# A change to a kernel

A Trainium2 kernel in raw Bass. Each change is traced through the code before it is run; then its result is given, and at the end why.

## The inputs

From the reference program:

~~~python
D_MODEL = 1024
BATCH = 1
SEQ = 256
DEPTH = 2
N_MIXERS = 2
N_META = 16
D_FF = 2816
CONV_WIDTH = 3
HEAD_DIM = 64
V_DIM = 2 * HEAD_DIM
N_HEADS = D_MODEL // (2 * HEAD_DIM)
ROT_DIM = HEAD_DIM // 4
ROPE_THETA = 500000.0
Q_BLOCK = 128
FRONT_PAD = Q_BLOCK - N_META
N_CONV_LAYERS = (DEPTH + N_MIXERS - 1) // N_MIXERS
N_ATTN_LAYERS = DEPTH // N_MIXERS
NORM_EPS = 1e-6
SUBLN_EPS = 1e-5
NEG_INF = -1e30
DEPTH_2 = 1
HEAD_DIM_2 = 128
DSA_HEADS = 4
MOBA_HEADS = 4
IDX_HEADS = 8
IDX_DIM = 64
DSA_TOPK_MAX = 256
MOBA_BLOCK = 256
MOBA_TOPK = 3
D_FF_2 = -(-8 * D_MODEL // 768) * 256
ROPE_THETA_2 = 10000.0
EPS = 1e-6
NEG = -1e30
DSA_Q_BLOCK = 128
MOBA_Q_BLOCK = 32
DSA_W = DSA_HEADS * HEAD_DIM_2
MOBA_W = MOBA_HEADS * HEAD_DIM_2
IN_SIZES = (DSA_W, DSA_W, DSA_W, IDX_HEADS * IDX_DIM, IDX_DIM, IDX_HEADS,
            MOBA_W, MOBA_W, MOBA_W, D_MODEL, D_MODEL)
IN_W = sum(IN_SIZES)
N_MOD = 6
_drawn_inputs = setup_inputs
def setup_inputs(seed=0):
    out = dict(first_inputs(seed))
    for name, value in second_inputs(seed + 1).items():
        if name != "x":
            out[name + "_2"] = value
    return out
def setup_inputs(seed=0):
    import zlib
    import numpy as np
    out = dict(_drawn_inputs(seed))
    spreads = {}
    factors = {'attn_subln_g': 4.648,
     'ln_ffn2': 3.121,
     'b_mod_2': 3.16,
     'g_mix_norm_2': 8.0,
     'g_ffn_norm_2': 6.875,
     'g_q_dsa_2': 8.0,
     'g_k_dsa_2': 8.0,
     'g_q_moba_2': 8.0,
     'g_k_moba_2': 8.0}
    for name, (base, spread) in spreads.items():
        noise = np.random.default_rng([zlib.crc32(name.encode()), seed]).standard_normal(out[name].shape)
        drawn = base * np.exp(spread * noise) if base else spread * noise
        out[name] = __import__('jax').numpy.asarray(drawn.astype(out[name].dtype))
    for name, factor in factors.items():
        out[name] = (out[name] * factor).astype(out[name].dtype)
    return out
~~~

## The kernel

This version passes the check below. Parts that the changes do not touch are left out, as marked.

~~~python
import math
from contextlib import ExitStack
import numpy as np
import concourse.bass as bass
from concourse import mybir
F32, F32R, BF16 = mybir.dt.float32, mybir.dt.float32r, mybir.dt.bfloat16
ACT = mybir.ActivationFunctionType
ALU = mybir.AluOpType
AX = mybir.AxisListType
P = 128
D = 1024
KT = D // P
SEQ, META = 256, 16
# ... lines 14 to 16 left out
UNIT = 2048
RING = 4
GROUP = 4
# ... lines 20 to 22 left out
EPS, SUBLN_EPS = 1e-6, 1e-5
HEADS1, HEADS2, IDX_HEADS = 8, 4, 8
TOPK = min(256, SEQ // 4)
IDX_SCALE = (IDX_HEADS ** -0.5) * (64 ** -0.5)
MOD_UNITS = 24
MOD_PARTS = 4
MOD_PER = MOD_UNITS // MOD_PARTS
COPIED = 5
PITCH = 320
V_LN = 0
# ... lines 33 to 35 left out
V_GFFN = V_GMIX + 8
V_GQK = V_GFFN + 8
# ... lines 38 to 40 left out
V_ALL = V_LAM + 4
C_ONES, C_IDENT, C_ROT1, C_ROT2, C_ROTI, C_COS1, C_SIN1, C_MASK = 0, 128, 256, 384, 512, 640, 912, 1184
# ... lines 43 to 48 stand in the diff
        self.cols = SEQ + 2 if name == "gate_up" and plan["u"] > N_SHIFTED else tokens
        self.u0, self.t0 = plan["u"], plan["t"]
# ... lines 51 to 61 left out
        done = self.t0
# ... lines 63 to 68 stand in the diff
                last = n % 2 == 1
            if last:
                done += 8 if k_outer else GROUP
                plan["used"].append(("tile_done", done))
            else:
                plan["mid"] += 1
# ... lines 75 to 80 stand in the diff
def build(nc, w_units, mod_units, x_in, vectors, constants, tables2, out):
    ctx = ExitStack()
    with ctx:
        def sb(name, shape, dt=F32):
            return ctx.enter_context(nc.sbuf_tensor(name, shape, dt))
        def sem(name):
            return ctx.enter_context(nc.semaphore(name))
        plan = {"u": 0, "t": 0, "quad": False, "mid": 0, "used": [], "tails": 0, "after_tail": True}
        stages = {}
        def stage(name, key, units, tiles, tokens, k_outer, quad=False):
            stages[key] = Stage(plan, name, units, tiles, tokens, k_outer, quad,
                                tail=k_outer and key not in ("br_dsa", "br_moba"))
        for layer in range(2):
# ... lines 94 to 100 left out
            else:
                stage("qkv", "qkv", 12, 24, TOK, False, True)
# ... lines 103 to 109 stand in the diff
        stage("gate_up", ("up", 4), 22, 44, SEQ, False)
# ... lines 111 to 129 left out
        def at(name, offset, shape, dt=F32):
            return nc.alloc_sbuf_tensor_at(name, shape, dt, offset=arena_at + offset)
# ... lines 132 to 144 left out
        KB = 1024
        qkv2 = {n: at(n, i * 4 * KB, [P, 4, SEQ]) for i, n in enumerate(("q_a", "k_a"))}
        v_a = at("v_a", 8 * KB, [P, 2, HEADS2, P])
# ... lines 148 to 158 stand in the diff
        z_hi = at("z_hi", 16 * KB, [P, 8, SEQ], F32R)
        z_lo = at("z_lo", 24 * KB, [P, 8, SEQ], F32R)
        raw = sb("raw_weights", [P, RING, UNIT])
        w_hi = sb("w_hi", [P, RING, UNIT], F32R)
        w_lo = sb("w_lo", [P, RING, UNIT], F32R)
# ... lines 164 to 168 left out
        x_hi = nc.alloc_sbuf_tensor_at("x_hi", [P, KT, PITCH], F32R, offset=x_at)
        x_lo = nc.alloc_sbuf_tensor_at("x_lo", [P, KT, PITCH], F32R, offset=x_at + x_bytes)
# ... lines 171 to 189 left out
        vec = sb("vec", [P, V_ALL])
# ... lines 191 to 197 stand in the diff
        con = sb("con", [P, C_KEPT])
# ... lines 199 to 203 left out
        ones, ident, rot2, rot_i = (con[:, c * P:c * P + P] for c in range(4))
        rot1, cos1, sin1 = tab1[:, 0:P], tab1[:, P:P + TOK], tab1[:, P + TOK:P + 2 * TOK]
        ps = ctx.enter_context(nc.psum_tensor("ps", [P, 8, 512], F32))
        raw_loaded = [sem(f"raw_loaded{i}") for i in range(RING)]
# ... lines 208 to 210 left out
        S = {n: sem(n) for n in (
# ... lines 212 to 215 left out
            "silu_c_ready", "mod_first", "mod_used", "mod_psum", "mod_evicted", "lam_in", "lam_sums", "lam_exp",
# ... lines 217 to 222 stand in the diff
            def __init__(self):
                self.n = {}
            def up(self, name, k=1):
                self.n[name] = self.n.get(name, 0) + k
                return self.n[name]
# ... lines 228 to 234 stand in the diff
            return (st.t0 + 7) % 8
# ... lines 236 to 241 left out
        def _(sp):
            sp.dma_start(vec[:, :], vectors).then_inc(vectors_loaded, 16)
# ... lines 244 to 274 left out
        def _(pe):
# ... lines 276 to 284 left out
            def wait_bank(st, t, shift=0):
                n = st.evicted(t - (3 if st.quad else 7))
                if t < st.t0 + 8:
                    if st.after_tail:
                        return
# ... lines 290 to 297 stand in the diff
                    pe.wait_ge(S["lo_ready"], u + 1 + 4 * i)
                    for kk in range(4):
                        k = 4 * half + kk
                        hi_first = x_base is not None and k == 0 and st.u0 > 0
# ... lines 302 to 308 stand in the diff
                                hi_passes(ps[:, st.bank(t), 0:st.cols], u % RING, m * P, xs[0][:, 0, 0:st.cols])
                        if x_base is not None:
# ... lines 311 to 321 stand in the diff
                                    bank_busy(m)
# ... lines 323 to 329 left out
                    if half == 0:
                        ins.then_inc(S["weights_used"], 1)
# ... lines 332 to 456 left out
            def bank7_free():
                for name, n in (("v_stored", c.now("turned")), ("rotation_read", c.now("rotated")),
                                ("head_std", c.now("head_sums")), ("act_in_ready", I0["qkv"] + c.now("head_spread"))):
                    if n:
                        pe.wait_ge(S[name], n)
# ... lines 462 to 464 left out
                pe.wait_ge(S["tile_evicted"], qkv.evicted(qkv.t0 + GROUP * (V_GROUP[g] + 1)))
# ... lines 466 to 476 left out
                pe.wait_ge(S["tile_evicted"], qkv.evicted(qkv.t0 + GROUP * (QK_GROUP[g] + 1)))
# ... lines 478 to 511 left out
            def head_sums(squares, bank, columns=range(8), last=7):
                for n in columns:
                    ins = pe.matmul(ps[:, bank, n:n + 1], squares[:, n // 2, (n % 2) * P:(n % 2) * P + P], ones[:, 0:1],
                                    start=True, stop=True)
                if columns[-1] == last:
                    ins.then_inc(S["head_sums"], 1)
                    c.up("head_sums")
            def head_spread(heads, banks):
                pe.wait_ge(S["head_columns"], c.now("head_sums"))
                for h, bank in zip(heads, (b for b in banks for _ in range(2))):
                    for half in range(2):
                        n = 2 * h + half
                        ins = pe.matmul(ps[:, bank, (n % 4) * P:(n % 4) * P + P],
                                        head_col[:, 8 + n:9 + n].broadcast_to([P, P]), ident, start=True, stop=True)
                ins.then_inc(S["head_spread"], 1)
                c.up("head_spread")
# ... lines 528 to 576 left out
                pe.wait_ge(S["tile_evicted"], attn_out.evicted(attn_out.t0))
# ... lines 578 to 644 left out
            def small_group():
                u = w_in.u0
                pe.wait_ge(S["lo_ready"], u + 1)
                for k in range(KT):
# ... lines 649 to 656 left out
                    if 1 <= k < 7:
# ... lines 658 to 665 stand in the diff
                pe.wait_ge(S["tile_evicted"], w_in.evicted(w_in.t0 + GROUP))
                pe.matmul(ps[:, 3, 0:SEQ], rot_i, ki[:, :], start=True, stop=True)
# ... lines 668 to 674 stand in the diff
                c.up("rotated")
            def rotate_qi(r):
                pe.wait_ge(S["tile_evicted"], w_in.evicted(w_in.t0 + GROUP * 2))
                rotate(rot_i, qi, r)
            def idx_scores(r):
                qt, heads = ((0, range(8)), (1, range(4)), (1, range(4, 8)))[r]
                n = P * (qt + 1)
                pe.wait_ge(S["roped"], 3)
                if r:
                    pe.wait_ge(S["idx_relu"], r)
                for b, i in enumerate(heads):
                    rows = slice(64 * (i % 2), 64 * (i % 2) + 64)
                    col = b // 2 * n
# ... lines 688 to 716 stand in the diff
                for comp in range(2):
                    head = 2 * pair + comp
                    pe.matmul(ps[:, 4 + comp, 0:n], q[:, head, P * qt:P * qt + P], k[:, head, 0:n],
                              start=True, stop=False)
                    ins = pe.matmul(ps[:, 4 + comp, 0 if which == 0 else n - P:n], ident_b[:, :], bias,
                                    start=False, stop=True)
                ins.then_inc(S["scored"], 1)
                c.up("scored")
            def turn_p2(s):
                n = s % 2 + 1
                pe.wait_ge(S["weights_ready"], c.up("weights_ready"))
                pe.wait_ge(S["pT_ready"], c.now("p_turned"))
                for comp in range(2):
                    for kt in range(n):
                        col = (comp * n + kt) * P
                        ins = pe.transpose(ps[:, 6, col:col + P], pair_b[:, comp, kt * P:(kt + 1) * P], ident)
                ins.then_inc(S["p_turned"], 1)
                c.up("p_turned")
            def values2(s):
                which, pair, n = s // 4, s // 2 % 2, s % 2 + 1
                v = (v_a, v_b)[which]
                bank7_free()
                pe.wait_ge(S["v_stored"], 6 + 2 * which + n)
                pe.wait_ge(S["pT_ready"], 16 + s + 1)
                for comp in range(2):
                    for kt in range(n):
                        ins = pe.matmul(ps[:, 7, comp * P:comp * P + P], v[:, kt, 2 * pair + comp, :],
# ... lines 744 to 779 stand in the diff
                4: [lambda: scores2(6), lambda: turn_p2(5)], 5: [lambda: values2(5)],
# ... lines 781 to 790 left out
        def _(dve):
# ... lines 792 to 819 left out
            def low_half():
                low_piece(2 if quarters[0] % 2 == 0 else 1)
            def bcast(row, T, n=2):
                return row[:, 0:T].unsqueeze(1).broadcast_to([P, n, T])
# ... lines 824 to 832 left out
                dve.tensor_tensor(gate, ps[:, b:b + 2, 0:C], bcast(rstd, C), ALU.mult).then_inc(S["tile_evicted"], 2)
                dve.wait_ge(S["tile_done"], t + 4 + 8 * i)
                dve.tensor_tensor(up, ps[:, b + 2:b + 4, 0:C], bcast(rstd, C), ALU.mult).then_inc(S["tile_evicted"], 2)
                dve.wait_ge(S["tile_evicted"], st.evicted(t + 4) + 8 * i)
# ... lines 837 to 1008 left out
            def ln(layer, which):
                at_col = V_LN + 8 * (6 * layer + which)
# ... lines 1011 to 1016 stand in the diff
            dve.tensor_scalar(g_out[:, 48:49], vec[:, V_SUB:V_SUB + 1], 1.0 - LAMBDA_INIT, None, ALU.mult)
            dve.tensor_tensor(lam[:, 0:2], vec[:, V_LAM:V_LAM + 4:2], vec[:, V_LAM + 1:V_LAM + 4:2], ALU.mult)
            dve.wait_ge(h_loaded, 16)
            update_and_prepare(TOK, 0, None, ln(0, 0), None, False, stages["up", 0], update=False,
                               between={5: lambda: split_to(1)})
# ... lines 1022 to 1037 left out
            for g in range(6):
# ... lines 1039 to 1045 left out
                                          ALU.mult).then_inc(S["tile_evicted"], 2)
                    dve.wait_ge(S["tile_evicted"], conv.evicted(t + 4))
# ... lines 1048 to 1061 left out
                else:
# ... lines 1063 to 1069 left out
                                          ALU.mult).then_inc(S["tile_evicted"], 2)
                        dve.wait_ge(S["tile_evicted"], conv.evicted(t + 2 + 2 * q))
                        dve.tensor_tensor(dst[:, :, :], dst[:, :, :], f[:, k:k + 2, :], ALU.mult)\
                           .then_inc(S["act_in_ready"], 1)
                    for q, src in enumerate((pair_a, pair_b)):
                        k = 4 * (g - 4) + 2 * q
                        dve.wait_ge(S["a_hi_ready"], E0["conv_in"] + 2 * (g - 4) + q + 1)
                        dve.tensor_tensor(a_lo[:, k:k + 2, 0:TOK], src[:, :, :], a_hi[:, k:k + 2, 0:TOK].bitcast(F32),
                                          ALU.subtract).then_inc(S["a_ready"], 2)
# ... lines 1079 to 1087 left out
            qkv = stages["qkv"]
# ... lines 1089 to 1095 stand in the diff
                    if scaled:
                        ins = dve.tensor_tensor(dst[:, m:m + 2, :], ps[:, b:b + 2, 0:T], bcast(rstd, T), ALU.mult)
                    else:
# ... lines 1099 to 1111 stand in the diff
                col = small[:, s % 4, :]
                dve.wait_ge(S["probs_ready"], 2 * s + 2)
# ... lines 1114 to 1117 left out
            def combine(s):
                n = META + P * (s % 2 + 1)
                col = factors()
# ... lines 1121 to 1131 left out
                dve.tensor_tensor(turned, ps[:, bank, 0:TOK], sin1, ALU.mult).then_inc(S["rotation_read"], 1)
                dve.tensor_tensor(x, x, cos1, ALU.mult).then_inc(S["vec_chain"], 1)
# ... lines 1134 to 1136 left out
            def head_roots(first=0, last=7):
                dve.wait_ge(S["head_std"], c.up("head_std"))
                dve.reciprocal(head_col[:, 8 + first:9 + last], head_col[:, first:last + 1]).then_inc(S["head_columns"], 1)
# ... lines 1140 to 1261 left out
                dve.tensor_tensor(x, x, cos, ALU.mult).then_inc(S["vec_chain"], 1)
                dve.wait_ge(S["rotation_read"], c.up("rotation_read"))
                dve.wait_ge(S["vec_chain"], c.up("vec_chain"))
                dve.tensor_tensor(x, x, dst, ALU.add).then_inc(S["roped"], 1)
# ... lines 1266 to 1280 left out
            def take_best(qt, times):
                x = score[:, qt, 0:P * (qt + 1)]
                for _ in range(times):
                    chain(dve.max(top8[:, :], x))
                    chain(dve.match_replace(x, top8[:, :], x, TAKEN))
            def select(qt):
                n = P * (qt + 1)
                x = score[:, qt, 0:n]
# ... lines 1289 to 1302 stand in the diff
                dve.wait_ge(S["p_turned"], c.now("p_turned"))
# ... lines 1304 to 1306 left out
                ins.then_inc(S["weights_ready"], 1)
# ... lines 1308 to 1330 stand in the diff
            dve.wait_ge(S["tile_done"], w_in.t0 + 4)
            dve.tensor_copy(ki[:, :], ps[:, 0, 0:SEQ])
            dve.tensor_copy(wi_T[:, :], ps[:, 1, 0:SEQ]).then_inc(S["tile_evicted"], 4)
            dve.wait_ge(S["tile_evicted"], w_in.evicted(w_in.t0 + 4))
# ... lines 1335 to 1340 stand in the diff
            low_half()
# ... lines 1342 to 1348 stand in the diff
            low_half()
# ... lines 1350 to 1391 stand in the diff
            peak2(4)
# ... lines 1393 to 1418 left out
                                  ALU.mult).then_inc(S["tile_evicted"], 2)
# ... lines 1420 to 1426 left out
                                      ALU.mult).then_inc(S["tile_evicted"], 2)
                if 1 <= n < 5:
                    m = 2 * (n - 1)
                    dve.wait_ge(S["tile_evicted"], moba.evicted(moba.t0 + m + 2))
# ... lines 1431 to 1449 left out
        def _(act):
# ... lines 1451 to 1477 left out
                act.wait_ge(S["tile_evicted"], st.evicted(t + 2) + 8 * i)
# ... lines 1479 to 1579 left out
            def soften(n, scale):
                s = c.now("scored")
                c.up("scored")
                col = small[:, s % 4, :]
                act.wait_ge(S["max_ready"], s + 1)
                if s:
# ... lines 1586 to 1594 stand in the diff
                act.activation(pT1[:, 0:w, :], ps[:, 6, 0:w * P].rearrange("p (w n) -> p w n", w=w), ACT.Copy)\
                   .then_inc(S["pT_ready"], 1)
            def store_o(s):
                head, cols = s // 2, slice(P * (s % 2), P * (s % 2) + P)
                act.wait_ge(S["pv_done"], s + 1)
                act.activation(o1[:, head, cols], ps[:, 6, 3 * P:4 * P], ACT.Copy).then_inc(S["o_evicted"], 1)
                if s == 8:
                    act.wait_ge(S["head_sums"], 1)
                act.activation(f[:, head % 4, cols], ps[:, 6, 3 * P:4 * P], ACT.Square).then_inc(S["head_sq"], 1)
# ... lines 1604 to 1619 left out
            def split():
                split_to(nxt[0] + 1)
# ... lines 1622 to 1694 left out
# ... lines 1695 to 1708 stand in the diff
                    act.wait_ge(S["idx_used"], 1)
# ... lines 1710 to 1720 stand in the diff
                act.activation(pT2[:, 0:w, :], ps[:, 6, 0:w * P].rearrange("p (w n) -> p w n", w=w), ACT.Copy)\
                   .then_inc(S["pT_ready"], 1)
            def store_o2(s):
                head = 4 * (s // 4) + 2 * (s // 2 % 2)
                cols = slice(P * (s % 2), P * (s % 2) + P)
                act.wait_ge(S["pv_done"], 16 + s + 1)
                act.activation(f[:, head:head + 2, cols], ps[:, 7, 0:2 * P].rearrange("p (a n) -> p a n", a=2), ACT.Copy)\
                   .then_inc(S["o_evicted"], 1)
            def branch_hi(which):
                heads = slice(4 * which, 4 * which + 4)
                act.wait_ge(S["o_evicted"], 16 + 4 * which + 4)
# ... lines 1732 to 1751 stand in the diff
# ... lines 1752 to 1755 left out
            store_p2(1)
# ... lines 1757 to 1774 stand in the diff
            exps2(5)
# ... lines 1776 to 1789 left out
# ... lines 1790 to 1796 stand in the diff
            split_to(end_of(dsa) + 3)
            split_to(end_of(moba) + 3)
            for m in range(0, 8, 2):
                act.wait_ge(S["act_in_ready"], I0["br"] + m // 2 + 1)
                act.activation(z_hi[:, m:m + 2, :], gates[:, m:m + 2, :], ACT.Copy).then_inc(S["a_hi_ready"], 1)
            up4 = stages["up", 4]
            act.wait_ge(S["mod_evicted"], MOD_PARTS)
# ... lines 1804 to 1829 left out
        half = dim // 2
        inv = (f32(theta) ** (-np.arange(0, dim, 2, dtype=f32) / f32(dim))).astype(f32)
        ang = (np.arange(tokens, dtype=f32)[None, :] * inv[:, None]).astype(f32)
        cos, sin = np.ones((P, tokens), f32), np.zeros((P, tokens), f32)
# ... lines 1834 to 1902 left out
~~~

## The check

Each version is built for the chip and then run in the instruction-level simulator with its race detector on. The run must end, and the outputs must be finite and agree with the reference within bounds. A version can fail by a data race, a semaphore race, a deadlock, NaN or inf, wrong values, a read of memory that it has not written, or a refusal by the build. The simulator fills memory that was never written with NaN and refuses most reads of bytes that still belong to an earlier tile.

## Change 1, to the kernel above

~~~diff
--- before.py
+++ after.py
@@ -43,6 +43,7 @@
 C_ALL = C_MASK + TOK
 C_KEPT = 4 * P
 N_SHIFTED = 190
+FIRST_ROW, ROW_GROUPS = 3, 6
 class Stage:
     def __init__(self, plan, name, units, tiles, tokens, k_outer, quad_banks=False, tail=False):
         self.name, self.units, self.tiles, self.T = name, units, tiles, tokens
@@ -63,6 +64,13 @@
         for n in range(units):
             if k_outer:
                 last = n == units - 1
+            elif name == "w_in" and FIRST_ROW <= n < FIRST_ROW + 2 * ROW_GROUPS:
+                if (n - FIRST_ROW) % 2 == 1:
+                    plan["used"].append(("rows_done", n - FIRST_ROW + 1))
+                else:
+                    plan["mid"] += 1
+                    plan["used"].append(("weights_used", plan["mid"]))
+                continue
             elif name == "w_in":
                 last = n % 2 == 0
             else:
@@ -75,6 +83,10 @@
                 plan["used"].append(("weights_used", plan["mid"]))
     def evicted(self, t):
         return t - self.e_shift
+    def tile(self, g):
+        if self.name != "w_in":
+            return self.t0 + GROUP * g
+        return self.t0 + GROUP * (g + 1 if g == 0 else g + 1 - ROW_GROUPS)
     def bank(self, t):
         first = 2 * GROUP if self.name == "w_in" else GROUP
         return (t - self.t0) % 4 if self.quad and t >= self.t0 + first else t % 8
@@ -103,7 +115,7 @@
                 stage("proj", "attn_out", 4, 8, SEQ, True)
                 stage("gate_up", ("up", 3), 22, 44, SEQ, False)
                 stage("down", ("down", 3), 11, 8, SEQ, True)
-        stage("w_in", "w_in", 23, 48, SEQ, False, True)
+        stage("w_in", "w_in", 23, 24, SEQ, False, True)
         stage("proj", "br_dsa", 2, 8, SEQ, True)
         stage("proj", "br_moba", 2, 8, SEQ, True)
         stage("proj", "w_out", 4, 8, SEQ, True)
@@ -148,11 +160,14 @@
         qkv2["q_b"] = at("q_b", 16 * KB, [P, 4, SEQ])
         qkv2["k_b"] = at("k_b", 20 * KB, [P, 4, SEQ])
         v_b = at("v_b", 24 * KB, [P, 2, HEADS2, P])
-        v2_T = at("v2_T", 12 * KB, [P, 4, SEQ])
+        row_k = at("row_k", 12 * KB, [P, 2, HEADS2, P])
         qi = at("qi", 28 * KB, [P, 4, SEQ])
         gates = at("gates", 32 * KB, [P, 16, SEQ])
+        row_tab = at("row_tab", 40 * KB, [P, 4, 2, 2, P])
         work1 = at("work1", 48 * KB, [P, 4, SEQ])
         work2 = at("work2", 52 * KB, [P, 4, SEQ])
+        row_parts = at("row_parts", 48 * KB, [P, 2, HEADS2, P])
+        row_out = at("row_out", 52 * KB, [P, 2, HEADS2, P])
         tab = at("tab", 56 * KB, [P, 4, SEQ])
         o2_hi = at("o2_hi", 0, [P, 8, SEQ], F32R)
         o2_lo = at("o2_lo", 8 * KB, [P, 8, SEQ], F32R)
@@ -191,7 +206,9 @@
         g_out = sb("g_out", [P, 49])
         gain2 = sb("gain2", [P, 16])
         silu_c = sb("silu_c", [P, KT])
-        eps = sb("eps", [P, 3])
+        eps = sb("eps", [P, 4])
+        q_col = sb("q_col", [P, 2, 8])
+        row_sum = sb("row_sum", [P, 8])
         small = sb("small", [P, 4, 8])
         lam = sb("lam", [P, 8])
         head_col = sb("head_col", [P, 16])
@@ -217,6 +234,8 @@
             "turned", "v_stored", "rotated", "rotation_read", "normed_heads", "roped", "qk_ready",
             "head_sq", "head_sums", "head_std",
             "scored", "max_ready", "probs_ready", "weights_ready", "p_turned", "pT_ready", "pv_done", "o_evicted",
+            "rows_done", "row_sums", "row_scaled", "row_products", "row_roped", "rows_turned", "rows_stored",
+            "tab_scaled", "tab_turned", "tab_stored",
             "idx_scored", "idx_relu", "idx_used", "sel_ready", "gate_ready",
             "vec_chain")}
         class Count:
@@ -228,7 +247,8 @@
             def now(self, name):
                 return self.n.get(name, 0)
         QK_GROUP, V_GROUP = (0, 2, 3, 5), (1, 4)
-        V_GROUP2 = (1, 4)
+        ROW_BANKS = ((0, 1), (2, 3))
+        ROW_V, ROW_QK = (0, 3), (1, 2, 4, 5)
         def end_of(st):
             return st.u0 + st.units
         def side_bank(st):
@@ -290,8 +310,19 @@
                     if st.first_fresh:
                         n = st.evicted(st.t0)
                 elif st.name == "w_in" and t < st.t0 + 3 * GROUP:
-                    n = st.evicted(st.t0 + GROUP)
+                    m = t - st.t0 - 2 * GROUP
+                    rows_free(ROW_GROUPS - 2 + m // 2, m % 2)
+                    return
                 pe.wait_ge(S["tile_evicted"], n + shift)
+            def rows_free(j, qt):
+                if j in ROW_V:
+                    pe.wait_ge(S["v_stored"], 6 + 2 * ROW_V.index(j) + qt + 1)
+                    return
+                n = ROW_QK.index(j)
+                if n % 2 == 0:
+                    pe.wait_ge(S["row_products"], 2 * n + qt + 1)
+                else:
+                    pe.wait_ge(S["row_scaled"], n - 1 + qt + 1)
             def group(st, g, xs, i=0, x_base=None, bank_busy=None, between=None):
                 for half in range(2):
                     u = st.u0 + 2 * g + half + (1 if st.name == "w_in" else 0)
@@ -302,7 +333,7 @@
                         if hi_first:
                             pe.wait_ge(S["x_hi_ready"], x_base + 1)
                             for m in range(GROUP):
-                                t = st.t0 + GROUP * g + m + (4 if st.name == "w_in" else 0)
+                                t = st.tile(g) + m
                                 wait_bank(st, t, 8 * i)
                                 if bank_busy is not None:
                                     bank_busy(m)
@@ -311,11 +342,11 @@
                             pe.wait_ge(S["x_ready"], x_base + k + 1)
                         if hi_first:
                             for m in range(GROUP):
-                                t = st.t0 + GROUP * g + m + (4 if st.name == "w_in" else 0)
+                                t = st.tile(g) + m
                                 pe.matmul(ps[:, st.bank(t), 0:st.cols], w_hi[:, u % RING, m * P:m * P + P],
                                           xs[1][:, 0, 0:st.cols], start=False, stop=False)
                         for m in range(0 if not hi_first else GROUP, GROUP):
-                            t = st.t0 + GROUP * g + m + (4 if st.name == "w_in" else 0)
+                            t = st.tile(g) + m
                             if k == 0:
                                 wait_bank(st, t, 8 * i)
                                 if bank_busy is not None:
@@ -658,8 +689,8 @@
                         mod_sums(3, 2, range(2 * k - 2, 2 * k))
             def bank7_free():
                 for name, n in (("v_stored", c.now("turned")), ("rotation_read", c.now("rotated")),
-                                ("head_std", c.now("head_sums")), ("normed_heads", c.now("head_spread") - 4),
-                                ("o_evicted", c.now("pv_done"))):
+                                ("head_std", c.now("head_sums")), ("tab_stored", c.now("tab_turned")),
+                                ("rows_stored", c.now("rows_turned")), ("o_evicted", c.now("pv_done"))):
                     if n:
                         pe.wait_ge(S[name], n)
             def key_and_weights():
@@ -668,7 +699,8 @@
                 for qt in range(2):
                     ins = pe.transpose(ps[:, 3, SEQ + qt * P:SEQ + (qt + 1) * P], wi_T[:, qt * P:(qt + 1) * P], ident)
                 ins.then_inc(S["rotated"], 1)
-                c.up("rotated")
+                ki_rotated.append(c.up("rotated"))
+            ki_rotated = []
             def rotate(matrix, src, r):
                 bank7_free()
                 pe.matmul(ps[:, 7, :], matrix, src[:, 2 * r:2 * r + 2, :], start=True, stop=True).then_inc(S["rotated"], 1)
@@ -688,29 +720,55 @@
                     ins = pe.matmul(ps[:, 4 + i % 2, col:col + n],
                                     qi[rows, i // 2, P * qt:P * qt + P], ki[rows, 0:n], start=True, stop=True)
                 ins.then_inc(S["idx_scored"], 1)
-            def turn_v(g, kt):
+            def turn_tab(n):
                 bank7_free()
-                pe.wait_ge(S["tile_evicted"], w_in.evicted(w_in.t0 + GROUP * (V_GROUP2[g] + 2)))
-                for m in range(4):
-                    ins = pe.transpose(ps[:, 7, m * P:(m + 1) * P], v2_T[:, m, kt * P:(kt + 1) * P], ident)
-                ins.then_inc(S["turned"], 1)
-                c.up("turned")
-            def qk_sums():
+                pe.wait_ge(S["tab_scaled"], n + 1)
+                for comp in range(2):
+                    for qt in range(2):
+                        at_col = (2 * comp + qt) * P
+                        ins = pe.transpose(ps[:, 7, at_col:at_col + P], gates[:, 2 * n + comp, qt * P:(qt + 1) * P], ident)
+                ins.then_inc(S["tab_turned"], 1)
+                c.up("tab_turned")
+            def turn_rows(n, qt):
                 bank7_free()
-                pe.wait_ge(S["head_sq"], c.up("head_sq"))
-                head_sums(f[:, 4:8, :], 7)
-            def qk_spread(r):
-                bank7_free()
-                head_spread((2 * r, 2 * r + 1), (7,))
-            def qk_rotate(name, r):
-                pe.wait_ge(S["normed_heads"], c.now("head_spread") - 4 - 1 + r)
-                rotate(rot2, qkv2[name], r)
+                pe.wait_ge(S["row_roped"], 2 * n + qt + 1)
+                for m in range(HEADS2):
+                    ins = pe.transpose(ps[:, 7, m * P:(m + 1) * P], row_out[:, qt, m, :], ident)
+                ins.then_inc(S["rows_turned"], 1)
+                c.up("rows_turned")
+            def rows(j, between):
+                for half in range(2):
+                    u = w_in.u0 + FIRST_ROW + 2 * j + half
+                    pe.wait_ge(S["lo_ready"], u + 1)
+                    for kk in range(4):
+                        k = 4 * half + kk
+                        wh, wl = (w[:, u % RING, 4 * P * kk:4 * P * (kk + 1)] for w in (w_hi, w_lo))
+                        for qt in range(2):
+                            if k == 0 and j == 0:
+                                pe.wait_ge(S["tile_evicted"], w_in.evicted(w_in.t0 + GROUP))
+                            elif k == 0 and j == 1 and qt == 0:
+                                pe.wait_ge(S["mod_evicted"], MOD_PARTS)
+                            elif k == 0 and j == 1:
+                                pe.wait_ge(S["rotation_read"], ki_rotated[0])
+                            elif k == 0:
+                                rows_free(j - 2, qt)
+                            dst = ps[:, ROW_BANKS[j % 2][qt], :]
+                            xh, xl = (x[:, k, qt * P:(qt + 1) * P] for x in (x_hi, x_lo))
+                            pe.matmul(dst, xh, wh, start=k == 0, stop=False)
+                            pe.matmul(dst, xl, wh, start=False, stop=False)
+                            ins = pe.matmul(dst, xh, wl, start=False, stop=k == KT - 1)
+                            if k == KT - 1:
+                                ins.then_inc(S["rows_done"], 1)
+                        for job in between.get(k, ()):
+                            job()
+                        if k == 3:
+                            ins.then_inc(S["weights_used"], 1)
             def scores2(s):
                 which, pair, qt = s // 4, s // 2 % 2, s % 2
                 q, k = (qkv2["q_a"], qkv2["k_a"]) if which == 0 else (qkv2["q_b"], qkv2["k_b"])
                 n = P * (qt + 1)
                 bias = sel[:, qt, 0:n] if which == 0 else mask[:, TOK - P:TOK]
-                pe.wait_ge(S["roped"], 7 if which == 0 else 11)
+                pe.wait_ge(S["rows_stored"], 4 if which == 0 else 8)
                 pe.wait_ge(S["sel_ready"], 2)
                 pe.wait_ge(S["idx_relu"], 3)
                 pe.wait_ge(S["probs_ready"], 2 * c.now("scored"))
@@ -744,36 +802,24 @@
                                         pT2[:, comp * n + kt, :], start=kt == 0, stop=kt == n - 1)
                 ins.then_inc(S["pv_done"], 1)
                 c.up("pv_done")
-            def qk_jobs(name):
-                return {0: [lambda: qk_sums()], 2: [lambda: qk_spread(0)], 3: [lambda: qk_spread(1)],
-                        4: [lambda: qk_rotate(name, 0)], 5: [lambda: qk_rotate(name, 1)]}
             small_group()
             xs = (x_hi, x_lo)
             group(w_in, 0, xs, between={1: [lambda: key_and_weights()]})
-            def first_banks(m):
-                if m == 2:
-                    pe.wait_ge(S["mod_evicted"], 4)
-                if m == 3:
-                    pe.wait_ge(S["rotation_read"], c.now("rotated"))
-            group(w_in, 1, xs, bank_busy=first_banks, between={
-                0: [lambda: rotate_qi(0)], 1: [lambda: rotate_qi(1)],
-                3: [lambda: idx_scores(0)], 6: [lambda: idx_scores(1)]})
-            group(w_in, 2, xs, between={
-                0: [lambda: turn_v(0, 0)], 1: [lambda: turn_v(0, 1)], 2: [lambda: idx_scores(2)]})
-            group(w_in, 3, xs, between=qk_jobs("q_a"))
-            group(w_in, 4, xs, between=qk_jobs("k_a"))
-            group(w_in, 5, xs, between={
-                0: [lambda: turn_v(1, 0)], 1: [lambda: turn_v(1, 1)],
-                2: [lambda: scores2(0)],
-                4: [lambda: scores2(1), lambda: turn_p2(0)], 5: [lambda: values2(0)],
-                6: [lambda: scores2(2), lambda: turn_p2(1)], 7: [lambda: values2(1)]})
-            group(w_in, 6, xs, between={
-                0: [lambda: scores2(3), lambda: turn_p2(2)],
-                1: [lambda: values2(2), lambda: qk_sums()],
-                2: [lambda: turn_p2(3)],
-                3: [lambda: values2(3), lambda: qk_spread(0)], 4: [lambda: qk_spread(1)],
-                5: [lambda: qk_rotate("q_b", 0)], 6: [lambda: qk_rotate("q_b", 1)]})
-            group(w_in, 7, xs, between=qk_jobs("k_b"))
+            rows(0, {
+                0: [lambda: rotate_qi(0)], 1: [lambda: rotate_qi(1)], 2: [lambda: turn_tab(0)],
+                3: [lambda: idx_scores(0)], 4: [lambda: turn_tab(1)], 6: [lambda: idx_scores(1)]})
+            rows(1, {0: [lambda: turn_tab(2)], 1: [lambda: turn_tab(3)], 2: [lambda: idx_scores(2)]})
+            rows(2, {4: [lambda: turn_rows(0, 0)], 6: [lambda: turn_rows(0, 1)]})
+            rows(3, {6: [lambda: turn_rows(1, 0)], 7: [lambda: turn_rows(1, 1)]})
+            rows(4, {
+                1: [lambda: scores2(0)],
+                3: [lambda: scores2(1), lambda: turn_p2(0)], 4: [lambda: values2(0)],
+                5: [lambda: scores2(2), lambda: turn_p2(1)], 6: [lambda: values2(1)],
+                7: [lambda: scores2(3), lambda: turn_p2(2)]})
+            rows(5, {
+                0: [lambda: values2(2)], 1: [lambda: turn_p2(3)], 2: [lambda: values2(3)],
+                4: [lambda: turn_rows(2, 0)], 6: [lambda: turn_rows(2, 1)]})
+            group(w_in, 7, xs, between={5: [lambda: turn_rows(3, 0)], 7: [lambda: turn_rows(3, 1)]})
             group(w_in, 8, xs, between={
                 0: [lambda: scores2(4)],
                 2: [lambda: scores2(5), lambda: turn_p2(4)], 3: [lambda: values2(4)],
@@ -1011,6 +1057,7 @@
                 return vec[:, at_col:at_col + 8]
             dve.memset(eps[:, 0:1], EPS)
             dve.memset(eps[:, 1:2], SUBLN_EPS)
+            dve.memset(eps[:, 3:4], P * EPS)
             dve.wait_ge(vectors_loaded, 16)
             for n in range(4):
                 dve.tensor_scalar(g_out[:, 8 * n:8 * n + 8], ln(n // 2, 1 + 4 * (n % 2)), 0.5, None, ALU.mult)
@@ -1089,7 +1136,7 @@
             tail(stages["down", 2], g_out[:, 16:24], qkv, ln(1, 2))
             before_evictions(qkv, part=2)
             def evict4(st, g, dst, T, scaled):
-                t = st.t0 + GROUP * g + (4 if st.name == "w_in" else 0)
+                t = st.tile(g)
                 for m in (0, 2):
                     b = st.bank(t + m)
                     dve.wait_ge(S["tile_done"], t + m + 2)
@@ -1099,13 +1146,17 @@
                         ins = dve.tensor_copy(dst[:, m:m + 2, :], ps[:, b:b + 2, 0:T])
                     ins.then_inc(S["tile_evicted"], 2)
                 dve.wait_ge(S["tile_evicted"], st.evicted(t + 4))
-            def maxima(n, scale):
+            def maxima(n, scale, by=None):
                 s = c.now("scored")
                 c.up("scored")
                 col = small[:, s % 4, :]
                 dve.wait_ge(S["scored"], s + 1)
                 chain(dve.tensor_reduce(col[:, 0:2], ps[:, 4:6, 0:n], AX.X, ALU.max))
-                dve.tensor_scalar(col[:, 2:4], col[:, 0:2], -scale, None, ALU.mult).then_inc(S["max_ready"], 1)
+                if by is None:
+                    ins = dve.tensor_scalar(col[:, 2:4], col[:, 0:2], -scale, None, ALU.mult)
+                else:
+                    ins = dve.scalar_tensor_tensor(col[:, 2:4], col[:, 0:2], -1.0, by, ALU.mult, ALU.mult)
+                ins.then_inc(S["max_ready"], 1)
             def factors():
                 s = c.now("weights_ready")
                 c.up("weights_ready")
@@ -1289,14 +1340,40 @@
                 chain(dve.tensor_scalar(x, x, TAKEN / 2, NEG, ALU.is_gt, ALU.mult))
                 dve.tensor_tensor(sel[:, qt, 0:n], x, mask[:, META + P - P * qt:META + P - P * qt + n],
                                   ALU.add).then_inc(S["sel_ready"], 1)
-            def qk_norm(n, name, r):
-                x = qkv2[name][:, 2 * r:2 * r + 2, :].rearrange("p a n -> p (a n)")
-                dve.wait_ge(S["head_spread"], c.up("head_spread"))
-                dve.scalar_tensor_tensor(x, x, vec[:, V_GQK + n:V_GQK + n + 1], ps[:, 7, :], ALU.mult, ALU.mult)\
-                   .then_inc(S["normed_heads"], 1)
-                dve.wait_ge(S["normed_heads"], c.up("normed_heads"))
+            def scale_tables():
+                for n in range(4):
+                    dve.tensor_scalar(gates[:, 2 * n:2 * n + 2, :], tab[:, 0:2, :], vec[:, V_GQK + n:V_GQK + n + 1], None,
+                                      ALU.mult).then_inc(S["tab_scaled"], 1)
+            def row_roots(n):
+                dve.wait_ge(S["head_std"], c.up("head_std"))
+                dst = q_col[:, n // 2, :] if n % 2 == 0 else head_col[:, 8:16]
+                dve.reciprocal(dst, head_col[:, 0:8]).then_inc(S["head_columns"], 1)
+            def row_rope(n, qt):
+                if n % 2 == 0:
+                    j = ROW_QK[n]
+                    src = ps[:, ROW_BANKS[j % 2][qt], :].rearrange("p (a n) -> p a n", a=HEADS2)
+                    dve.wait_ge(S["row_sums"], 2 * n + qt + 1)
+                else:
+                    src = row_k[:, qt, :, :]
+                    dve.wait_ge(S["row_scaled"], n - 1 + qt + 1)
+                dve.wait_ge(S["tab_stored"], 4)
+                if n or qt:
+                    dve.wait_ge(S["row_roped"], 2 * n + qt)
+                straight, crossed, dst = row_parts[:, 0, :, :], row_parts[:, 1, :, :], row_out[:, qt, :, :]
+                cos, sin = (bcast(row_tab[:, n, comp, qt, :], P, HEADS2) for comp in range(2))
+                dve.tensor_tensor(straight, src, cos, ALU.mult).then_inc(S["vec_chain"], 1)
+                dve.tensor_tensor(crossed, src, sin, ALU.mult).then_inc(S["row_products"], 1)
+                dve.wait_ge(S["vec_chain"], c.up("vec_chain"))
+                dve.wait_ge(S["row_products"], c.up("row_products"))
+                if n:
+                    dve.wait_ge(S["rows_turned"], 2 * n - 2 + qt + 1)
+                half = P // 2
+                dve.tensor_tensor(dst[:, :, 0:half], straight[:, :, 0:half], crossed[:, :, half:P], ALU.subtract)
+                dve.tensor_tensor(dst[:, :, half:P], straight[:, :, half:P], crossed[:, :, 0:half], ALU.add)\
+                   .then_inc(S["row_roped"], 1)
             def peak2(s):
-                maxima(P * (s % 2 + 1), P ** -0.5)
+                first = 4 * (s % 2) + 2 * (s // 2 % 2)
+                maxima(P * (s % 2 + 1), None, q_col[:, s // 4, first:first + 2])
             def normalise(s):
                 n = P * (s % 2 + 1)
                 col = factors()
@@ -1308,23 +1385,6 @@
                 c.up("p_turned")
             def store(g, dst):
                 evict4(w_in, g, dst[:, :, :], SEQ, False)
-            def qk_jobs(n, name, best=0):
-                low_half()
-                low_half()
-                if best:
-                    take_best(1, 1)
-                head_roots()
-                low_half()
-                if best > 1:
-                    take_best(1, 1)
-                qk_norm(n, name, 0)
-                if best > 2:
-                    take_best(1, 1)
-                qk_norm(n, name, 1)
-                if best > 3:
-                    take_best(1, best - 3)
-                rotation(work1, 0, qkv2[name], 0)
-                rotation(work1, 0, qkv2[name], 1)
             u0 = w_in.u0
             split_to(u0 + 4)
             mod_evict(3, 2)
@@ -1335,6 +1395,7 @@
             split_to(u0 + 5)
             dve.wait_ge(tables_loaded, 16)
             rotation(work1[:, 0, :], 1, ki[:, :])
+            scale_tables()
             split_to(u0 + 6)
             store(0, qi)
             rotation(work1, 1, qi, 0)
@@ -1342,7 +1403,6 @@
             rotation(work1, 1, qi, 1)
             low_half()
             idx_add(0)
-            store(1, v2_T)
             low_half()
             low_half()
             idx_add(1)
@@ -1350,42 +1410,53 @@
             low_half()
             idx_add(2)
             take_best(0, TOPK // 8 - 3)
-            store(2, qkv2["q_a"])
-            low_half()
-            qk_jobs(0, "q_a", 4)
-            store(3, qkv2["k_a"])
-            low_half()
-            qk_jobs(1, "k_a", TOPK // 8 - 4)
-            dve.wait_ge(S["turned"], 8)
-            store(4, v2_T)
+            row_rope(0, 0)
+            low_half()
+            row_rope(0, 1)
+            low_half()
+            row_roots(0)
             take_best(0, 3)
+            low_half()
+            low_half()
+            take_best(1, 1)
+            low_half()
+            take_best(1, 2)
+            row_roots(1)
+            low_half()
+            take_best(1, 2)
+            row_rope(1, 0)
+            low_half()
+            row_rope(1, 1)
+            low_half()
+            take_best(1, 3)
             for qt in range(2):
                 select(qt)
-            low_half()
-            low_half()
-            low_half()
             peak2(0)
+            low_half()
             normalise(0)
             peak2(1)
             low_half()
             normalise(1)
             peak2(2)
             low_half()
-            store(5, qkv2["q_b"])
             normalise(2)
             peak2(3)
             low_half()
             normalise(3)
-            head_roots()
-            low_half()
-            qk_norm(2, "q_b", 0)
-            qk_norm(2, "q_b", 1)
-            rotation(work1, 0, qkv2["q_b"], 0)
-            rotation(work1, 0, qkv2["q_b"], 1)
-            store(6, qkv2["k_b"])
-            low_half()
-            low_half()
-            qk_jobs(3, "k_b")
+            row_rope(2, 0)
+            low_half()
+            row_rope(2, 1)
+            row_roots(2)
+            low_half()
+            low_half()
+            low_half()
+            low_half()
+            row_roots(3)
+            low_half()
+            row_rope(3, 0)
+            low_half()
+            row_rope(3, 1)
+            low_half()
             store(7, gates[:, 0:4, :])
             low_half()
             low_half()
@@ -1586,9 +1657,9 @@
                     act.wait_ge(S["weights_ready"], s)
                 for comp in range(2):
                     act.activation(pair_a[:, comp, 0:n], ps[:, 4 + comp, 0:n], ACT.Exp, bias=col[:, 2 + comp:3 + comp],
-                                   scale=scale, accum_out=col[:, 4 + comp:5 + comp]).then_inc(S["probs_ready"], 1)
+                                   scale=scale[comp], accum_out=col[:, 4 + comp:5 + comp]).then_inc(S["probs_ready"], 1)
             def exps(s):
-                soften(META + P * (s % 2 + 1), 64 ** -0.5)
+                soften(META + P * (s % 2 + 1), (64 ** -0.5, 64 ** -0.5))
             def store_p(s):
                 w = s % 2 + 2
                 act.wait_ge(S["p_turned"], c.up("p_turned"))
@@ -1695,14 +1766,37 @@
             before_evictions(up3, side_bank(up3))
             gate_up(3)
             tail(stages["down", 3], w_in, None, full=True)
-            def qk_squares(group, name):
-                act.wait_ge(S["tile_evicted"], w_in.evicted(w_in.t0 + GROUP * (group + 2)))
-                act.activation(f[:, 4:8, 0:SEQ], qkv2[name][:, :, :], ACT.Square).then_inc(S["head_sq"], 1)
-            def qk_std(n):
-                act.wait_ge(S["head_sums"], 3 + n + 1)
+            def row_squares(n, qt):
+                j = ROW_QK[n]
+                act.wait_ge(S["rows_done"], 2 * j + qt + 1)
+                for m in range(HEADS2):
+                    ins = act.activation(f[:, 4 + m, qt * P:(qt + 1) * P], ps[:, ROW_BANKS[j % 2][qt], m * P:(m + 1) * P], ACT.Square,
+                                         accum_out=row_sum[:, 4 * qt + m:4 * qt + m + 1])
+                ins.then_inc(S["row_sums"], 1)
+            def row_std(n):
+                act.wait_ge(S["row_sums"], 2 * n + 2)
                 act.wait_ge(S["head_columns"], 3 + n)
-                act.activation(head_col[:, 0:8], ps[:, 7, 0:8], ACT.Sqrt,
-                               bias=eps[:, 0:1], scale=1.0 / P).then_inc(S["head_std"], 1)
+                bias, scale = (eps[:, 3:4], 1.0) if n % 2 == 0 else (eps[:, 0:1], 1.0 / P)
+                act.activation(head_col[:, 0:8], row_sum[:, :], ACT.Sqrt, bias=bias, scale=scale)\
+                   .then_inc(S["head_std"], 1)
+            def row_scale(n, qt):
+                j = ROW_QK[n]
+                act.wait_ge(S["head_columns"], 3 + n + 1)
+                if n == 3:
+                    act.wait_ge(S["row_products"], 4)
+                for m in range(HEADS2):
+                    ins = act.activation(row_k[:, qt, m, :], ps[:, ROW_BANKS[j % 2][qt], m * P:(m + 1) * P], ACT.Identity,
+                                         scale=head_col[:, 8 + 4 * qt + m:9 + 4 * qt + m])
+                ins.then_inc(S["row_scaled"], 1)
+            def store_rows(n, qt):
+                dst = qkv2[("q_a", "k_a", "q_b", "k_b")[n]]
+                act.wait_ge(S["rows_turned"], 2 * n + qt + 1)
+                act.activation(dst[:, :, qt * P:(qt + 1) * P], ps[:, 7, :].rearrange("p (a n) -> p a n", a=HEADS2),
+                               ACT.Copy).then_inc(S["rows_stored"], 1)
+            def store_tab(n):
+                act.wait_ge(S["tab_turned"], n + 1)
+                act.activation(row_tab[:, n, :, :, :], ps[:, 7, :].rearrange("p (a b n) -> p a b n", a=2, b=2),
+                               ACT.Copy).then_inc(S["tab_stored"], 1)
             def relu(r):
                 act.wait_ge(S["idx_scored"], r + 1)
                 if r == 2:
@@ -1710,11 +1804,14 @@
                 dst = (work1, work2)[r % 2][:, :, :].rearrange("p (b a) n -> p b (a n)", b=2)
                 act.activation(dst, ps[:, 4:6, :], ACT.Relu).then_inc(S["idx_relu"], 1)
             def store_v2(n):
-                act.wait_ge(S["turned"], 6 + n + 1)
-                act.activation((v_a, v_b)[n // 2][:, n % 2, :, :], ps[:, 7, :].rearrange("p (a n) -> p a n", a=4),
+                j, qt = ROW_V[n // 2], n % 2
+                act.wait_ge(S["rows_done"], 2 * j + qt + 1)
+                act.activation((v_a, v_b)[n // 2][:, qt, :, :],
+                               ps[:, ROW_BANKS[j % 2][qt], :].rearrange("p (a n) -> p a n", a=HEADS2),
                                ACT.Copy).then_inc(S["v_stored"], 1)
             def exps2(s):
-                soften(P * (s % 2 + 1), P ** -0.5)
+                first = 4 * (s % 2) + 2 * (s // 2 % 2)
+                soften(P * (s % 2 + 1), [q_col[:, s // 4, first + comp:first + comp + 1] for comp in range(2)])
             def store_p2(s):
                 w = 2 * (s % 2 + 1)
                 act.wait_ge(S["p_turned"], c.up("p_turned"))
@@ -1732,20 +1829,34 @@
                 act.activation(o2_hi[:, heads, :], f[:, heads, 0:SEQ], ACT.Copy).then_inc(S["a_hi_ready"], 1)
             split_to(w_in.u0 + 6)
             split()
+            store_tab(0)
             relu(0)
+            store_tab(1)
             split()
             relu(1)
-            split()
             store_v2(0)
             store_v2(1)
+            store_tab(2)
+            store_tab(3)
+            split()
             relu(2)
             split()
-            for n, (group, name) in enumerate(((2, "q_a"), (3, "k_a"))):
-                split()
-                qk_squares(group, name)
-                qk_std(n)
-                split()
-            split()
+            row_squares(0, 0)
+            row_squares(0, 1)
+            row_std(0)
+            split()
+            store_rows(0, 0)
+            split()
+            store_rows(0, 1)
+            row_squares(1, 0)
+            row_squares(1, 1)
+            row_std(1)
+            row_scale(1, 0)
+            row_scale(1, 1)
+            split()
+            store_rows(1, 0)
+            split()
+            store_rows(1, 1)
             store_v2(2)
             store_v2(3)
             exps2(0)
@@ -1757,18 +1868,27 @@
             exps2(2)
             store_o2(1)
             split()
-            qk_squares(5, "q_b")
             store_p2(2)
             exps2(3)
             store_o2(2)
-            qk_std(2)
+            row_squares(2, 0)
+            row_squares(2, 1)
+            row_std(2)
             store_p2(3)
             store_o2(3)
             split()
-            split()
-            qk_squares(6, "k_b")
-            qk_std(3)
-            split()
+            store_rows(2, 0)
+            split()
+            store_rows(2, 1)
+            row_squares(3, 0)
+            row_squares(3, 1)
+            row_std(3)
+            row_scale(3, 0)
+            row_scale(3, 1)
+            split()
+            store_rows(3, 0)
+            split()
+            store_rows(3, 1)
             split()
             exps2(4)
             store_p2(4)
@@ -1790,7 +1910,7 @@
             split()
             split()
             for k in range(4):
-                act.wait_ge(S["tile_evicted"], w_in.evicted(w_in.t0 + GROUP * (k + 9)))
+                act.wait_ge(S["tile_evicted"], w_in.evicted(w_in.t0 + GROUP * (k + 3)))
                 act.activation(gates[:, 4 * k:4 * k + 4, :], gates[:, 4 * k:4 * k + 4, :], ACT.Sigmoid)\
                    .then_inc(S["gate_ready"], 1)
             dsa, moba = stages["br_dsa"], stages["br_moba"]
~~~

### Trace

1. The hunks, in order.
- Constants `FIRST_ROW, ROW_GROUPS = 3, 6`; `Stage` marks w_in units 3..14 with `rows_done` or `weights_used`; new `tile(g)`; w_in drops from 48 tiles to 24.
- Arena: `v2_T` becomes `row_k` (12 KB). New `row_tab` at 40 KB inside `gates`; `row_parts` and `row_out` on `work1` and `work2`. New `q_col`, `row_sum`, `eps[:, 3]`, ten semaphores.
- PE: `rows_free`, `rows` (banks 0..3), `turn_tab` and `turn_rows` (bank 7), new `bank7_free` list, new `scores2` wait.
- DVE: `scale_tables`, `row_roots`, `row_rope`, `maxima(by=)`; `qk_norm` and `qk_jobs` removed.
- ACT: `row_squares`, `row_std`, `row_scale`, `store_rows`, `store_tab`; `store_v2` reads row banks; `soften` takes pointer scales; the sigmoid wait uses `k + 3`.

2. Unit and tile counts. Units 0 and 2 give `done` t0+4 and t0+8. Units 3..14 `continue`. Units 16, 18, 20, 22 give t0+12..t0+24, matching 24 tiles. `tile(0)` = t0+4, `tile(7)` = t0+4·2 = t0+8, `tile(10)` = t0+20. Group 7 uses u0+15, the first unit after `rows(5)` (u0+14). The sigmoid for k=0 waits t0+12, the eviction of group 7. Slot release: unit 3 waits `weights_used` (incremented at `k == 3`); unit 4 waits `rows_done` 2, which `rows(0)` reaches at k=7, qt=1; unit 14 waits 12. The counts agree.

3. Banks for `rows`. j=0 takes banks 0, 1 after `tile_evicted` t0+4, which follows the copies of `ki` and `wi_T`. j=1 takes bank 2 after `mod_evicted` 4 and bank 3 after `rotation_read` of the ki rotation. j=2 waits `v_stored` 7, 8 (`store_v2(0)`, `(1)`). j=3 waits `row_products` 1, 2; `row_rope(0, qt)` itself waited `row_sums`, so the ACT reads are over too. j=4 waits `row_scaled` 1, 2; j=5 waits `v_stored` 9, 10. Group 7 tile m uses bank m: `rows_free(4, qt)` gives `row_products` 5, 6 and `rows_free(5, qt)` gives `row_scaled` 3, 4. Each bank has its reader's increment as guard. Each matmul writes 512 fp32 columns, one bank; the first of each three has `start=k == 0`.

4. Bank 7. `turned` stays at 6 on PE, so that wait is trivially met. `turn_tab` and `turn_rows` are guarded by `tab_stored`, `rows_stored`, `rotation_read` and `o_evicted`. Is a cycle formed? ACT order `store_tab(0), relu(0), store_tab(1), relu(1), store_v2(0,1), store_tab(2,3), relu(2)` follows the PE order of the producers, and the later ACT blocks do too. `lo_ready` depends on `split` and `low_half`, which call `split_to` and `low_piece`, whose bodies are left out; the total of calls is not formed here.

5. `scale_tables` writes `gates[:, 0:8]` (32–40 KB) after the `tables_loaded` wait and reads `tab`. `turn_tab(n)` waits `tab_scaled` n+1. `store(7, gates[:, 0:4])` later overwrites those bytes; DVE has by then waited `tab_stored` 4, which follows `tab_turned` 4. `row_tab` is 4·2·2·128·4 = 8192 bytes, 40–48 KB, aliasing `gates[:, 8:16]`. Those are first written by `store(9)`, which waits `tile_done` of group 9, and PE reaches that through `turn_rows(3, 1)` and `row_roped` 8. Ordered.

6. `row_parts` on `work1` and `row_out` on `work2`. `relu(2)` writes `work1`; `idx_add(2)` precedes `row_rope(0, 0)` on DVE, but its lines are left out. Between ropes, `row_roped >= 2n + qt` orders the rewrite of `straight` and `crossed` behind the last reads. `row_out[:, qt]` is rewritten at n after `rows_turned` 2n−1+qt: n=1, qt=0 gives 1, the turn that read it. `row_k` at n=3 waits `row_products` 4, the last read in `row_rope(1, 1)`.

7. `row_sum`. Each column is written by one `accum_out` before `row_std` reads it behind `row_sums` 2n+2. Is the rewrite at n+1 ordered after the read in `row_std(n)`? `row_squares(1, 0)` waits only `rows_done` 5. For odd n the chain `head_std`, `row_roots`, `head_columns`, `row_scale` closes it. For n=0: `store_rows(0, 1)` waits `rows_turned` 2; of what that follows, `row_roped` 2 does not carry `head_std`, since `row_rope(0, 1)` precedes `row_roots(0)`. A `split()` in between may, through unseen waits. This write-after-read on one engine stays open as a possibility.

8. `f[:, 4:8]`. `row_squares` writes the squares into `f[:, 4 + m, qt * P:(qt + 1) * P]` as scratch. `row_squares(2, *)` and `(3, *)` repeat the same bytes as n=0, 1 with waits chained through DVE between. `store_o2(4..7)` writes `f[:, 4:8]` later, after `pv_done` 21 and up. `store_o2(0..3)` use heads 0..3, disjoint from the scratch.

9. `q_col`. `row_roots(0)` writes `q_col[:, 0]` and increments `head_columns` to 4. `row_std(1)` waits 4 on ACT, so `exps2(0)` reads its scale in order. On DVE, `peak2(0)` reads it after `row_roots(1)` waited `head_std`, which follows that ACT wait. For `q_col[:, 1]`: `row_roots(2)` gives 6, `row_std(3)` waits 6, then `exps2(4)`; `row_roots(3)` covers `peak2(4)`. Index: `first = 4 * qt + 2 * pair` matches `row_sum[:, 4 * qt + m]`. In `scalar_tensor_tensor` both SBUF inputs start at partition 0.

10. Values. For q: 1/sqrt(Σ + 128·eps) equals 128^-0.5 / sqrt(mean + eps), the old product of norm and score scale. The bias is −max·scale, and the mask scaled by a positive factor still underflows. Rope: `crossed[j] = x[j]·g[j]·sin[j]`; out[i] = x[i]g[i]cos − x[i+64]g[i+64]sin[i+64], the half rotation if `tab[:, 1]` holds the same unsigned sine in both halves. The sign sat in `rot2` before, and the table lines are left out. The weight view `4 * P * kk` needs a unit laid out as [kk, 512]; the old use `m * P` at k=0 fits kk·512 + m·128.

11. Removed waits. `qk_norm` took `normed_heads`, `head_spread`; `dve.wait_ge(S["turned"], 8)` guarded `v2_T`, now gone. `head_sq` is no longer counted. `scores2` waits `rows_stored` 4 and 8, reached by `store_rows(1, 1)` and `(3, 1)`. `q_b`, `k_b` have their own bytes; `values2` still waits `v_stored` up to 10. `rows_free(j)` waits on counts with one incrementing engine each, so no count is ambiguous. The first `dst` write in `row_rope` has no increment, but the second, on the same in-order DVE queue, carries `row_roped`.

12. Progress sample. `turn_rows(0, 0)` at `rows(2)` k=4 needs `lo_ready` u0+9 first and `row_rope(0, 0)`, which needs `rows_done` 3 from `rows(1)`: already past. `rows(4)` k=0 needs `row_scale(1, 0)`, needing `row_roots(1)`, which sits four `low_half` after `row_roots(0)`; those units' slots were freed by `rows(1)` and `rows(2)`. No cycle appears in the printed lines.

13. Weighing. No certain fault turned up. The open points are the `row_sum` rewrite of step 7, a possible data race, and the unseen split counts, a possible deadlock. The riskiest new access is PE overwriting banks 0..3 while ACT and DVE read them, closed by `rows_free` with `row_products`, `row_scaled` and `v_stored`. The forecast is a pass.

Verdict before the run: it passes the check (chance of passing: 62 in 100).

### Result

The version passed the check. It also gave the right result on a Trainium2 chip.

## Why change 1 passed

A near version failed with a data race:

~~~text
PsumBankConflict: PSUM bank conflict (core 0): DVE READ(ps) and the earlier Activation READ(ps) both use PSUM bank 2, partitions 0-31, and nothing orders them: the earlier instruction is Activation instruction #589 and engine DVE is only synchronized with Activation instructions through #584.
Prior Instruction I-13989 : ACT Activation out=[dt.float32@f_set+1904:[[2176, 128], [1, 128]], dt.float32@row_sum_set+3:[[8, 128], [1, 1]]] in=[dt.float32@ps_set+1408:[[4096, 128], [1, 128]], 0, 1, 0] func=ActivationFunctionType.Square  update:S[row_sums]++1
[cut]
~~~

From that version to this one:

~~~diff
--- before.py
+++ after.py
@@ -321,5 +321,4 @@
                 n = ROW_QK.index(j)
                 if n % 2 == 0:
-                    pe.wait_ge(S["row_sums"], 2 * n + qt + 1)
                     pe.wait_ge(S["row_products"], 2 * n + qt + 1)
                 else:
@@ -1354,9 +1353,11 @@
                     j = ROW_QK[n]
                     src = ps[:, ROW_BANKS[j % 2][qt], :].rearrange("p (a n) -> p a n", a=HEADS2)
-                    dve.wait_ge(S["rows_done"], 2 * j + qt + 1)
+                    dve.wait_ge(S["row_sums"], 2 * n + qt + 1)
                 else:
                     src = row_k[:, qt, :, :]
                     dve.wait_ge(S["row_scaled"], n - 1 + qt + 1)
                 dve.wait_ge(S["tab_stored"], 4)
+                if n or qt:
+                    dve.wait_ge(S["row_roped"], 2 * n + qt)
                 straight, crossed, dst = row_parts[:, 0, :, :], row_parts[:, 1, :, :], row_out[:, qt, :, :]
                 cos, sin = (bcast(row_tab[:, n, comp, qt, :], P, HEADS2) for comp in range(2))
~~~

The weak spot is a row bank with two readers. For even `n`, ACT's `row_squares` and DVE's `row_rope` both read `ps[:, ROW_BANKS[j % 2][qt], :]`. The Trainium skill (PSUM — Partial Sum Buffer) states the rule: two engines on one bank and quadrant collide even when both only read, and the readers get wrong data. The message applies the same rule.

The line that holds is `dve.wait_ge(S["row_sums"], 2 * n + qt + 1)`. The fourth Square carries that increment, so DVE reads only after ACT's reads end.

The near version waited on `rows_done` there, the count ACT also waits on, so both readers were released together. The prior instruction I-13989 reads `ps` offset 1408 = 2·512 + 3·128 (bank 2, m=3), writes `row_sum` column 3 and increments `row_sums`. `row_rope` reads bank 2 directly only for n=0, j=1, qt=0, so this is likely the last Square of `row_squares(0, 0)` against the first product of `row_rope(0, 0)`; the DVE instruction is cut off.

The near version's `row_sums` wait in `rows_free` held back only PE. It can go now, since `row_products` follows `row_sums` on DVE. The near version on a chip: not run.

The trace in hindsight. Step 3 decided it, quoting "`row_rope(0, qt)` itself waited `row_sums`", but only as a guard for PE's overwrite. No step tested ACT's read against DVE's read of one bank, and step 13 ranked PE's overwrite riskiest.

Step 12 is false at "four `low_half` after `row_roots(0)`": three stand between. Step 11 is false at "`head_sq` is no longer counted": `store_o` still increments it. Step 4 is false at "the later ACT blocks do too": PE issues `scores2(3)` before `turn_p2(2)`, while ACT runs `store_p2(2)` before `exps2(3)`.

Steps 4, 5 (`store(9)`), 6 (`idx_add`), 10 (sine table) and 12 (freed slots) rested on left-out lines. Step 7 skipped n=2, which has n=0's shape. The result shows no deadlock, right values on the chip, and no race reported on the `row_sum` rewrite.

To carry over. When a change has ScalarE and VectorE both read one matmul result straight from PSUM, check that one waits on the other's completion increment; both waiting on the matmul's semaphore leaves two reads of one bank unordered.
